# A change to a kernel

A Trainium2 kernel in raw Bass. Each change is traced through the code before it is run; then its result is given, and at the end why.

## The inputs

From the reference program:

~~~python
D_MODEL = 1024
BATCH = 1
SEQ = 1024
DEPTH = 2
DEC_BATCH = 8
DEC_SEQ = 8
PAST_LEN = 8192
PAGE_SIZE = 128
N_AB_LAYERS = (DEPTH + 1) // 2
N_CD_LAYERS = DEPTH // 2
D_A = D_MODEL // 2
CONV_A = 3
N_HEADS_B = 8
NOPE_DIM = 64
ROPE_DIM = 32
V_DIM = 64
Q_RANK = 384
KV_RANK = 256
ROPE_THETA = 10000.0
Q_BLOCK = 128
D_C = D_MODEL // 2
CONV_C = 31
D_D = D_MODEL // 2
G_D = 8
CHUNK = 128
D_FF = ((8 * D_MODEL // 3 + 255) // 256) * 256
D_IN_AB = 3 * D_A + Q_RANK + KV_RANK + ROPE_DIM
D_MIX_AB = D_A + N_HEADS_B * V_DIM
D_IN_CD = 2 * D_C + 2 * D_D
D_MIX_CD = D_C + D_D
EPS = 1e-6
NEG_INF = -1e30
SCALE_B = (NOPE_DIM + ROPE_DIM) ** -0.5
kernel_name = 'hybrid_shortconv_mla_conformer_gmlp_step'
~~~

The reference program's inputs, by name, type and shape:

~~~text
x_prompt: float32 [1, 1024, 1024]
x_sample: float32 [8, 8, 1024]
cache_ckv: float32 [1, 640, 128, 256]
cache_kpe: float32 [1, 640, 128, 32]
state_conv_a: float32 [1, 8, 2, 512]
state_conv_c: float32 [1, 8, 30, 512]
page_table: int32 [8, 64]
c_prompt: float32 [1, 1024]
c_sample: float32 [8, 1024]
w_mod: float32 [2, 1024, 6144]
b_mod: float32 [2, 6144]
norm_mix_pre: float32 [2, 1024]
norm_mix_post: float32 [2, 1024]
norm_ffn_pre: float32 [2, 1024]
norm_ffn_post: float32 [2, 1024]
w_in_ab: float32 [1, 1024, 2208]
conv_a_w: float32 [1, 3, 512]
q_norm: float32 [1, 384]
w_q_up: float32 [1, 384, 768]
kv_norm: float32 [1, 256]
w_kv_up: float32 [1, 256, 1024]
w_out_ab: float32 [1, 1024, 1024]
w_in_cd: float32 [1, 1024, 2048]
conv_c_w: float32 [1, 31, 512]
conv_c_b: float32 [1, 512]
ln_c_g: float32 [1, 512]
ln_c_b: float32 [1, 512]
ln_v_g: float32 [1, 512]
ln_v_b: float32 [1, 512]
w_spatial: float32 [1, 8, 128, 128]
b_spatial: float32 [1, 8, 128]
w_out_cd: float32 [1, 1024, 1024]
w_ffn_gate: float32 [2, 1024, 2816]
w_ffn_up: float32 [2, 1024, 2816]
w_ffn_down: float32 [2, 2816, 1024]
~~~

## The kernel

This version passes the check below. Parts that the changes do not touch are left out, as marked.

~~~python
from contextlib import ExitStack
import numpy as np
import concourse.bass as bass
from concourse import mybir
ALU = mybir.AluOpType
ACT = mybir.ActivationFunctionType
AX = mybir.AxisListType
F32 = mybir.dt.float32
F32R = mybir.dt.float32r
I32 = mybir.dt.int32
ds = bass.ds
P = 128
D = 1024
KD = D // P
NPR = 1024
NB, NT = 8, 8
NSA = NB * NT
T = NPR + NSA
Q = T // 4
DA = 512
KA = DA // P
NH, NOPE, ROPE, VD = 8, 64, 32, 64
QR, KR = 384, 256
QH = NOPE + ROPE
# ... lines 25 to 34 left out
SCALE = float(QH) ** -0.5
NEG = -1e30
G4 = 4
NPAIR = NB // 2
# ... lines 39 to 47 left out
M_SHM, M_SCM, M_GM, M_SHF, M_SCF, M_GF = 0, 8, 16, 24, 32, 40
NM = 48
# ... lines 50 to 127 left out
        ins = pe.matmul(c.ps[32 * q:32 * q + 32, bank, 0:Q], c.ones[:, 0:32], sq[:, q * Q:(q + 1) * Q],
                        start=start, stop=stop, skip_group_check=True)
# ... lines 130 to 132 left out
        ins = pe.matmul(c.ps[:, bank + q, 0:Q], c.first_rows[32 * q:32 * q + 32, :], packed[32 * q:32 * q + 32, :],
                        start=True, stop=True)
# ... lines 135 to 144 left out
        self.computed, self.emptied, self.passed = sems(nc, cm, "computed", "emptied", "passed")
# ... lines 146 to 151 left out
    def hi(self, act, u, turn, n, m=P):
# ... lines 153 to 155 left out
    def lo(self, pool, u, turn, m=P):
# ... lines 157 to 167 left out
    def products(self, pe, u, turn, n, HS, m=P):
# ... lines 169 to 171 left out
def three_pass(pe, ps, bank, w, HS, K, col, m, k0=0, k1=None):
# ... lines 173 to 184 left out
class Units:
    P1 = 4 * KD
    LAST = 48 * (NGRP - 1)
    SEAM = LAST + 4 * KD
    END = SEAM + 48
# ... lines 190 to 213 left out
def stage_tail(c, HS, l, w_out, spill, nxt, out, ring, split, w_ahead):
    nc = c.nc
    Y = c.Y
# ... lines 217 to 221 left out
    with Stage(nc) as cm:
# ... lines 223 to 230 left out
        sg = tile(nc, cm, "sg", [P, T])
# ... lines 232 to 247 left out
        sig_done, gated, hid_hi, hid_lo, y_set, f_squared, f_taken, turned, o_copied = sems(
            nc, cm, "sig_done", "gated", "hid_hi", "hid_lo", "y_set", "f_squared", "f_taken", "turned", "o_copied")
# ... lines 250 to 265 left out
        def bank(n):
            return c.ps[:, n % NB6, 0:Q]
        def qs(q):
            return slice(q * Q, (q + 1) * Q)
# ... lines 270 to 513 left out
        def _(act):
            def to_hi(t, slot, u, turn, done):
                if done is not None:
                    act.wait_ge(computed, done)
                act.wait_ge(w_in[u], 16 * turn + 16)
                act.activation(slots[slot][:, 0, :], raw[u][:, :], ACT.Copy).then_inc(w_hi, 1)
# ... lines 520 to 581 left out
            def scaled_high(q, k):
# ... lines 583 to 586 left out
                t, bias, scale = h_next[k % 4][:, 0:n], c.mod[:, m + shift + k, 0:1], c.mod[:, m + part + k, 0:1]
# ... lines 588 to 672 left out
            with act.Fori(1, NGRP - 1) as i:
                def sigmoids(f):
# ... lines 675 to 732 left out
            def next_high(k):
                layer, part, shift = nxt
                act.wait_ge(h_made, 32 + 24 + k + 1)
                act.activation(HS[:, 0, k, 3 * Q:NPR], h_next[k % 4][:, 0:QP], ACT.Identity,
                               bias=c.mod[:, NM * layer + shift + k, 0:1]).then_inc(h_hi, 1)
# ... lines 738 to 763 left out
        def _(pool):
            def to_lo(t, slot, u):
                pool.wait_ge(w_hi, t + 1)
                pool.tensor_tensor(slots[slot][:, 1, :], raw[u][:, :], slots[slot][:, 0, :].bitcast(F32), ALU.subtract
                                   ).then_inc(w_lo, 1)
# ... lines 769 to 839 left out
        def _(dve):
# ... lines 841 to 879 left out
            def fold(p, q):
                j = 4 * p + q
                dve.wait_ge(x_acc, 4 * j + 3)
                dve.tensor_tensor(x_sum[:, 0:Q], x_sum[:, 0:Q], x_sum[:, Q:2 * Q], ALU.add).then_inc(x_acc, 1)
# ... lines 884 to 1020 left out
            def finish(d, q):
                n = U.close(d, q)
                dve.wait_ge(computed, n + 1)
                dve.tensor_tensor(Y[:, d, qs(q)], Y[:, d, qs(q)], bank(n), ALU.add).then_inc(y_set, 1)
                dve.wait_ge(y_set, 8 * q + d + 1)
                dve.sem_inc(freed_dve, 1)
# ... lines 1027 to 1116 left out
MW = 512
# ... lines 1118 to 1123 left out
        ins = pe.matmul(c.ps[CP * kk:CP * kk + CP, bank, :], c.cpad[:, k0 + kk, :], panel[:, kk, :], start=start, stop=stop,
                        skip_group_check=True)
# ... lines 1126 to 1128 left out
def stage_begin(c, X, spill, x_spilled):
    nc = c.nc
    with Stage(nc) as cm:
# ... lines 1132 to 1144 left out
        square = panel[3][:, 0:D // MW, :].rearrange("p k n -> p (k n)")
# ... lines 1146 to 1175 left out
        def _(sp):
# ... lines 1177 to 1199 left out
        def _(pool):
# ... lines 1201 to 1208 left out
        def _(act):
# ... lines 1210 to 1243 left out
        def _(pe):
# ... lines 1245 to 1299 left out
        def _(dve):
# ... lines 1301 to 1347 left out
FRONT = ([("cq", s) for s in range(3)] + [("ckv", s) for s in range(2)] + [("kpe", 0)]
         + [("gi", 0), ("xa", 0), ("gi", 1), ("xa", 1), ("go", 0), ("gi", 2), ("xa", 2), ("go", 1), ("gi", 3), ("xa", 3),
            ("go", 2), ("go", 3)])
def front_column(t):
    kind, s = FRONT[t]
# ... lines 1353 to 1355 left out
def stage_front(c, HS, ya, cq, ckv, kq, tab, ctok, spill, x_spilled):
# ... lines 1357 to 1360 left out
    NFT = len(FRONT)
    NSL, NBK = 4, 5
    N = 4 * NFT
    NTL = NPR // P + 1
    units = [(t, q) for q in range(4) for t in range(NSL)] + [(t, q) for t in range(NSL, NFT) for q in range(4)]
    at = {u: n for n, u in enumerate(units)}
    by_act = [FRONT[t][0] not in ("xa", "go") for t, q in units]
    freed_count = [sum(b == by_act[n] for b in by_act[:n + 1]) for n in range(N)]
# ... lines 1369 to 1377 left out
    with Stage(nc) as cm:
# ... lines 1379 to 1384 left out
        last_t = tile(nc, cm, "z_last_t", [18, DA])
# ... lines 1386 to 1401 left out
        (p_half, p_copied, p_turned, p_summed, p_set, conv_step, last_set, last_turned, last_out, stored) = sems(
            nc, cm, "p_half", "p_copied", "p_turned", "p_summed", "p_set", "conv_step", "last_set", "last_turned",
            "last_out", "stored")
        block = cm.enter_context(nc.Block())
        def qs(q):
            return slice(q * Q, (q + 1) * Q)
        def bank(n):
            return c.ps[:, n % NBK, 0:Q]
        def wait_free(eng, n):
            eng.wait_ge(freed_act if by_act[n] else freed_dve, freed_count[n])
# ... lines 1412 to 1417 left out
        def _(sp):
# ... lines 1419 to 1461 left out
        def _(pe):
# ... lines 1463 to 1535 left out
        def _(act):
# ... lines 1537 to 1539 left out
            def high(q, k):
                n = Q if q < 3 else QP
                act.wait_ge(h_made, 8 * q + k + 1)
                t, bias, scale = hr[k % 4][:, 0:n], c.mod[:, M_SHM + k, 0:1], c.mod[:, M_SCM + k, 0:1]
                act.activation(HS[:, 0, k, q * Q:q * Q + n], t, ACT.Identity, bias=bias, scale=scale)
                act.activation(t, t, ACT.Identity, bias=bias, scale=scale).then_inc(h_hi, 1)
            def to_hi(t):
                if t >= 4:
                    act.wait_ge(computed, hi_after[t] + 1)
                act.wait_ge(w_in[t % 2], 16 * (t // 2 - 1) + 16)
                act.activation(w[t % NSL][:, 0, :], raw[t % 2][:, :], ACT.Copy).then_inc(w_hi, 1)
            def empty(n):
                t, q = units[n]
                kind, s = FRONT[t]
                act.wait_ge(computed, n + 1)
                if kind in ("cq", "ckv"):
                    width = QR if kind == "cq" else KR
                    if s == 0:
                        dst = ss[kind == "ckv"][:, qs(q)]
                    else:
# ... lines 1560 to 1564 left out
                        dst = sq[m % 2]
                    act.activation(dst, bank(n), ACT.Square, scale=width ** -0.5).then_inc(squared, 1)
                    dst = (cq if kind == "cq" else ckv)[:, s, qs(q)]
# ... lines 1568 to 1586 left out
            def copy_tokens(t):
# ... lines 1588 to 1591 left out
                dst = ct[t % 2][:, :] if t < NTL - 1 else ctok[:, :]
# ... lines 1593 to 1620 left out
        def _(pool):
# ... lines 1622 to 1626 left out
            def to_lo(t):
                pool.wait_ge(w_hi, t - 1)
                pool.tensor_tensor(w[t % NSL][:, 1, :], raw[t % 2][:, :], w[t % NSL][:, 0, :].bitcast(F32), ALU.subtract
                                   ).then_inc(w_lo, 1)
            def add(n):
# ... lines 1632 to 1636 left out
                acc = ss[t == 4][:, qs(q)]
# ... lines 1638 to 1651 left out
        def _(dve):
# ... lines 1653 to 1680 left out
            def invert(j):
                r = ss[j // 4][:, qs(j % 4)]
                dve.wait_ge(rooted, j + 1)
                dve.reciprocal(r, r).then_inc(inverse, 1)
# ... lines 1685 to 1698 left out
            def conv(j):
                step = Link(dve, conv_step, STEPS * j)
                yj = ya[:, j, :]
                def tap(n):
                    m = R_CA + KA * n + j
                    return c.par[:, 1, m:m + 1]
# ... lines 1705 to 1718 left out
            def empty(n):
                t, q = units[n]
                kind, s = FRONT[t]
# ... lines 1722 to 1775 left out
def stage_attention(c, cq, ckv, kq, tab, yb, qlat, qpe):
    nc = c.nc
    NQ = NPR // P
    NU = NH * NQ
    NP2 = NU // 2
    with Stage(nc) as cm:
# ... lines 1782 to 1812 left out
        def _(sp):
# ... lines 1814 to 1820 left out
        def _(pe):
# ... lines 1822 to 1914 left out
        def _(act):
# ... lines 1916 to 1954 left out
        def _(dve):
# ... lines 1956 to 1992 left out
            def invert(u):
                s = st[u % 4]
                dve.wait_ge(exped, u + 1)
                dve.reciprocal(s[:, 3:4], s[:, 2:3]).then_inc(inverted, 1)
# ... lines 1997 to 2007 left out
        def _(pool):
# ... lines 2009 to 2015 left out
            for r in range(4):
                pool.tensor_copy(qpe[32 * r:32 * r + 32, :, :, :],
                                 qa[64:96, :, NPR:T].rearrange("p h (b t) -> p b h t", b=NB)).then_inc(qpe_set, 1)
# ... lines 2019 to 2024 left out
def stage_paged(c, ckv, kq, ctok, qlat, qpe, yb, ring, w_next):
# ... lines 2026 to 2031 left out
    with Stage(nc) as cm:
# ... lines 2033 to 2042 left out
        acc = tile(nc, cm, "acc_all", [P, NPAIR, KR])
# ... lines 2044 to 2050 left out
        w_hi, w_lo = sems(nc, cm, "w_hi", "w_lo")
# ... lines 2052 to 2070 left out
        def _(sp):
# ... lines 2072 to 2074 left out
        def _(pool):
            for g in range(G):
                if g - NPB - 2 in AHEAD:
                    t = AHEAD.index(g - NPB - 2)
                    pool.wait_ge(w_hi, t + 1)
                    pool.tensor_tensor(ring[1][:, t, 1, :], ring[0][t][:, :], ring[1][:, t, 0, :].bitcast(F32), ALU.subtract
                                       ).then_inc(w_lo, 1)
# ... lines 2082 to 2098 left out
        def _(pe):
# ... lines 2100 to 2123 left out
            def scores(g):
# ... lines 2125 to 2137 left out
                for j in range(2):
                    for r in range(2):
                        rows = slice(64 * r, 64 * r + 64)
# ... lines 2141 to 2206 left out
        def _(act):
            def copy_t(g):
# ... lines 2209 to 2214 left out
                act.activation(kT[u][:, :, :].rearrange("p e n -> p (e n)"), KT_, ACT.Copy).then_inc(ct_act, 1)
            def copy_p(g):
# ... lines 2217 to 2220 left out
                act.activation(pt[u][:, :], PT_, ACT.Copy).then_inc(pt_set, 1)
# ... lines 2222 to 2231 left out
            for i in range(NPAIR):
                act.activation(own_p[:, i, :], own[:, i * NSA:(i + 1) * NSA], ACT.Exp, bias=own_b[:, i:i + 1],
                               scale=SCALE, accum_out=ls[:, i:i + 1]).then_inc(own_exped, 1)
            act.wait_ge(own_turned, 1)
            act.activation(own_pt[:, :, :].rearrange("p i r -> p (i r)"), ownT, ACT.Copy).then_inc(own_copied, 1)
            copy_t(0)
            copy_t(1)
            for g in range(G):
# ... lines 2240 to 2243 left out
                if g in AHEAD:
                    t = AHEAD.index(g)
                    act.wait_ge(w_in[t], 16)
                    act.activation(ring[1][:, t, 0, :], ring[0][t][:, :], ACT.Copy).then_inc(w_hi, 1)
        @block.vector
        def _(dve):
# ... lines 2250 to 2255 left out
            def maxes(g):
# ... lines 2257 to 2263 left out
                dve.tensor_scalar(mx[u][:, 1:2], mx[u][:, 0:1], -SCALE, None, ALU.mult).then_inc(biased, 1)
# ... lines 2265 to 2309 left out
                                      c.ps[:, 5 + k, :].rearrange("p (b h t) -> p h b t", b=NB, h=NH))
            ins.then_inc(o_copied, 1)
            dve.wait_ge(y_made, 1)
            for e in range(2):
                dve.tensor_copy(yb[64 * e:64 * e + 64, :, NPR:T],
                                c.ps[64 * e:64 * e + 64, e, 0:4 * NSA].rearrange("p (k t) -> p k t", k=4)
# ... lines 2316 to 2321 stand in the diff
TOKENS = [NTL - 1] + list(range(NTL - 1))
# ... lines 2323 to 2331 stand in the diff
    w_d = c.w_in_cd[0]
# ... lines 2333 to 2373 stand in the diff
    with Stage(nc) as cm:
        vn = tile(nc, cm, "v_tok", [P, NTL, DA])
        wmT = tile(nc, cm, "w_sp_t", [P, GD, P])
        wms = tile(nc, cm, "w_sp_s", [NSA, GD, NSA])
        bias = tile(nc, cm, "b_sp", [P, KA, P])
        zl = tile(nc, cm, "glu_3", [P, T])
        pacc = [tile(nc, cm, f"conv_part{u}", [P, T]) for u in range(2)]
        prod = [tile(nc, cm, f"tap_product{u}", [P, T]) for u in range(2)]
        zs = tile(nc, cm, "glu_hist_s", [P, NB, H0 + NT])
        last = tile(nc, cm, "glu_last", [P, KA, H0 + NSA])
        last_t = tile(nc, cm, "glu_last_t", [H0 + NSA, DA])
        stats = tile(nc, cm, "stats", [P, NTL, 6])
        mv = tile(nc, cm, "mean_var", [P, NTL, 2])
        rstd, nmr = mv[:, :, 1], mv[:, :, 0]
        Y = c.Y
        z = [Y[:, KA + j, :] for j in range(3)] + [zl[:, :]]
        gb = Y[0:NSA, KD - 1, 0:2 * DA].rearrange("p (a d) -> p a d", a=2)
# ... lines 2391 to 2397 stand in the diff
            nc, cm, "w_hi", "w_lo", "computed", "freed_act", "freed_dve", "conv_step", "prod_made", "pool_added", "y_set",
            "zs_set", "last_set", "windowed", "s_reduced", "sp_in", "w_turned", "w_masked", "rep_made", "rep_set",
            "bias_set")
        (v_stats, v_aggr, v_root, v_inv, v_norm, vs_step, stored, v_stored, last_turned, last_out, y_stored, cleared) = sems(
            nc, cm, "v_stats", "v_aggr", "v_root", "v_inv", "v_norm", "vs_step", "stored", "v_stored", "last_turned",
            "last_out", "y_stored", "cleared")
        (ln_added, ln_meant, centred, squared, ln_folded, ln_var, ln_root, ln_inv, ln_scaled, sig_done, shifted, yc_set, c_hi,
         c_lo, d_hi, d_lo) = sems(
# ... lines 2406 to 2408 left out
        def qs(q):
            return slice(q * Q, (q + 1) * Q)
        def four(ap):
            return ap.rearrange("p (k n) -> p k n", k=KA)
        def bank(n):
            return c.ps[:, n % NBK, :]
        def wait_free(eng, n):
            eng.wait_ge(freed_act if by_act[n] else freed_dve, freed_count[n])
        def z_ready(eng, j, q=3):
            eng.wait_ge(freed_dve, freed_count[at["a", j, q]])
# ... lines 2419 to 2433 stand in the diff
                if t >= 2:
                    sp.wait_ge(w_lo, t - 1)
                if t < len(CD_TILES):
                    kind, j = CD_TILES[t]
                    src = w_cols(w_d, CD_COLUMN[kind] + j * P)
                else:
                    src = w_cols(w_next, (t - len(CD_TILES)) * P)
# ... lines 2441 to 2450 left out
            sp.dma_start(c.new_c_s[0, :, 0:H0 - NT, :], c.state_conv_c[0, :, NT:H0, :]).then_inc(stored, 16)
# ... lines 2452 to 2457 left out
            sp.wait_ge(last_out, 1)
            sp.dma_start(c.new_c_p[0, 0], last_t[0:H0, :]).then_inc(stored, 16)
            for b in range(NB):
                sp.dma_start(c.new_c_s[0, b, H0 - NT:H0, :], last_t[H0 + b * NT:H0 + (b + 1) * NT, :]).then_inc(stored, 16)
# ... lines 2462 to 2466 left out
        def _(pe):
            def weights(slot, half, k):
                return wall[:, slot, half, k * P:(k + 1) * P]
            def columns(n):
                kind, j, q = CD_UNITS[n]
                t = CD_TILES.index((kind, j))
                pe.wait_ge(w_lo, t + 1)
# ... lines 2474 to 2477 left out
                ins.then_inc(computed, 1)
            def tokens(n):
                t = CD_UNITS[n][1]
                r = rows[t]
                pe.wait_ge(w_lo, 3 * KA)
# ... lines 2483 to 2487 left out
                ins.then_inc(computed, 1)
            def spatial(n):
                t = CD_UNITS[n][1]
                r = rows[t]
                pe.wait_ge(v_norm, TOKENS.index(t) + 1)
# ... lines 2493 to 2499 left out
                ins.then_inc(computed, 1)
            def turn_spatial(h):
                pe.wait_ge(sp_in, 16 * (GD + 3))
                if h:
                    pe.wait_ge(w_masked, 1)
                for g in range(4):
                    ins = pe.transpose(c.ps[:, 5, g * P:(g + 1) * P], wn[:, 4 * h + g, :], c.ident)
                ins.then_inc(w_turned, 1)
# ... lines 2508 to 2511 left out
            def row_sums():
                pe.wait_ge(rep_set, 1)
                for g in range(GD):
                    e = VD * (g % 2)
                    ins = pe.matmul(c.ps[e:e + VD, 5, (g // 2) * P:(g // 2 + 1) * P], c.ones[:, 0:VD], wmT[:, g, :],
                                    start=True, stop=True)
                ins.then_inc(rep_made, 1)
            def turn_last():
                pe.wait_ge(last_set, KA)
                pe.wait_ge(bias_set, KA)
# ... lines 2522 to 2557 stand in the diff
                        spatial(n)
                    else:
                        columns(n)
        @block.scalar
        def _(act):
            def to_hi(t):
                if t >= 4:
                    act.wait_ge(computed, hi_after[t] + 1)
# ... lines 2566 to 2584 stand in the diff
                    act.wait_ge(windowed, CONVC * j)
                act.activation(zs[:, :, 0:H0], c.stc[:, j, :].rearrange("p (b k) -> p b k", k=H0), ACT.Copy)
                act.activation(zs[:, :, H0:H0 + NT], samples(z[j]), ACT.Copy).then_inc(zs_set, 1)
                act.activation(last[:, j, :], z[j][:, NPR - H0:T], ACT.Copy).then_inc(last_set, 1)
            def window_tap(m):
                j, k = m // CONVC, m % CONVC
                if k == 0:
                    act.wait_ge(zs_set, j + 1)
                    if j >= 1:
                        act.wait_ge(s_reduced, j)
# ... lines 2595 to 2597 left out
            def gate(n):
                _, j, q = CD_UNITS[n]
                act.wait_ge(computed, n + 1)
                act.activation(z[j][:, qs(q)], bank(n)[:, 0:Q], ACT.Sigmoid).then_inc(freed_act, 1)
            def root(i):
# ... lines 2603 to 2605 left out
                act.activation(rstd[0:r, t:t + 1], rstd[0:r, t:t + 1], ACT.Sqrt, bias=c.eps[0:r, 0:1]).then_inc(v_root, 1)
            def normalise(i):
                t = TOKENS[i]
                r = rows[t]
                act.wait_ge(v_inv, 2 * i + 2)
                if t in (0, 1):
                    act.wait_ge(w_turned, 2)
                if 4 <= t < 8:
                    act.wait_ge(s_reduced, KA)
                act.activation(vn[0:r, t, :], bank(NV + i)[0:r], ACT.Identity, bias=nmr[0:r, t:t + 1],
# ... lines 2616 to 2649 stand in the diff
                if n == 2:
                    to_hi(2)
                    to_hi(3)
                for j in range(KA):
                    if n == 8 * j + 8:
                        history(j)
                kind = CD_UNITS[n][0]
                if kind == "g":
                    gate(n)
                for m in range(products_by(n - 1), products_by(n)):
                    product(m)
                    if kind == "v" and m == products_by(n - 1):
                        if n > NV:
                            normalise(n - NV - 1)
                        root(n - NV)
                for m in range(windows_by(n - 1), windows_by(n)):
                    window_tap(m)
# ... lines 2667 to 2696 stand in the diff
            def to_lo(t):
                pool.wait_ge(w_hi, t + 1)
# ... lines 2699 to 2756 stand in the diff
                j, d, h = steps[m]
                if j == 0:
                    z_ready(dve, 0, 2 * h + 1)
                    if d >= 1:
                        dve.wait_ge(conv_step, m)
                else:
                    if d == 0:
# ... lines 2764 to 2770 stand in the diff
                if d == 0:
                    cb = c.par[:, 1, R_CB + j:R_CB + j + 1]
                    ins = dve.tensor_scalar(acc, src, tap(j, d), cb, ALU.mult, ALU.add)
                else:
                    ins = dve.scalar_tensor_tensor(out=acc, in0=src, scalar=tap(j, d), in1=acc, op0=ALU.mult, op1=ALU.add)
# ... lines 2776 to 2784 stand in the diff
                dve.tensor_reduce(y, window, AX.X, ALU.add).then_inc(s_reduced, 1)
            def stat(i):
                t = TOKENS[i]
                r = rows[t]
                dve.wait_ge(computed, NV + i + 1)
                dve.bn_stats(stats[0:r, t, :], bank(NV + i)[0:r]).then_inc(v_stats, 1)
                dve.wait_ge(v_stats, i + 1)
                dve.bn_aggr(mv[0:r, t, :], stats[0:r, t, :]).then_inc(v_aggr, 1)
            def invert(i):
                t = TOKENS[i]
                r = rows[t]
                dve.wait_ge(v_root, i + 1)
                dve.reciprocal(rstd[0:r, t:t + 1], rstd[0:r, t:t + 1]).then_inc(v_inv, 1)
                dve.wait_ge(v_inv, 2 * i + 1)
                dve.tensor_scalar(nmr[0:r, t:t + 1], nmr[0:r, t:t + 1], rstd[0:r, t:t + 1], -1.0, ALU.mult, ALU.mult
                                  ).then_inc(v_inv, 1)
# ... lines 2801 to 2806 left out
            def mask(h):
                dve.wait_ge(w_turned, h + 1)
                for g in range(4):
                    ins = dve.tensor_tensor(wmT[:, 4 * h + g, :], c.ps[:, 5, g * P:(g + 1) * P], c.tril, ALU.mult)
                ins.then_inc(w_masked, 1)
# ... lines 2812 to 2824 left out
            def spatial(n):
                t = CD_UNITS[n][1]
                dve.wait_ge(computed, n + 1)
                if n == NS:
                    dve.wait_ge(y_set, 3)
# ... lines 2830 to 2843 left out
                ins.then_inc(freed_dve, 1)
            def take_a(n):
                _, j, q = CD_UNITS[n]
                dve.wait_ge(computed, n + 1)
                dve.wait_ge(freed_act, freed_count[at["g", j, q]])
                dve.tensor_tensor(z[j][:, qs(q)], bank(n)[:, 0:Q], z[j][:, qs(q)], ALU.mult).then_inc(freed_dve, 1)
            def take_u(n):
                _, s, q = CD_UNITS[n]
# ... lines 2852 to 2909 stand in the diff
                    gated(GATED[n])
                if kind == "u":
                    take_u(n)
                if n in LOW_D:
# ... lines 2914 to 2919 stand in the diff
    spill = nc.dram_tensor("x_spill", (P, KD, T), F32).ap()
    with ExitStack() as cm:
        c.ps = cm.enter_context(nc.psum_tensor("ps", [P, 8, 512], F32))
        c.cst = tile(nc, cm, "cst", [P, NC])
        c.ones = tile(nc, cm, "ones", [P, P])
        c.eps = tile(nc, cm, "eps", [P, 1])
# ... lines 2926 to 2931 left out
        c.Y = tile(nc, cm, "Y", [P, KD, T])
# ... lines 2933 to 2940 left out
        c.fold = c.cst[0:18, C_FOLD:C_FOLD + 9]
# ... lines 2942 to 2945 left out
        with ExitStack() as sc:
# ... lines 2947 to 2949 left out
            with ExitStack() as fr:
# ... lines 2951 to 2957 left out
                HS = tile(nc, fr, "HS_in", [P, 2, KD, T], F32R, side="right")
# ... lines 2959 to 2967 left out
        HS = tile(nc, cm, "HS", [P, 2, KD, T], F32R, side="right")
# ... lines 2969 to 3017 left out
~~~

## The check

Each version is built for the chip and then run in the instruction-level simulator with its race detector on. The run must end, and the outputs must be finite and agree with the reference within bounds. A version can fail by a data race, a semaphore race, a deadlock, NaN or inf, wrong values, a read of memory that it has not written, or a refusal by the build. The simulator fills memory that was never written with NaN and refuses most reads of bytes that still belong to an earlier tile.

## Change 1, to the kernel above

~~~diff
--- before.py
+++ after.py
@@ -2316,6 +2316,7 @@
                                 ).then_inc(y_copied, 1)
 CD_SLOT = (0, 3, 2, 1)
 CD_AHEAD = 5
+CD_ORDER = (2, 3, 0, 1)
 CD_TILES = [(kind, j) for j in range(KA) for kind in ("g", "a")] + [("v", s) for s in CD_SLOT] + [("u", s) for s in CD_SLOT]
 CD_COLUMN = {"a": 0, "g": DA, "u": 2 * DA, "v": 3 * DA}
 NTL = NPR // P + 1
@@ -2323,9 +2324,9 @@
 CD_UNITS = ([(kind, 0, q) for q in range(4) for kind in ("g", "a")]
             + [(kind, j, q) for j in range(1, KA) for kind in ("g", "a") for q in range(4)]
             + [("v", t, 0) for t in TOKENS] + [("s", t, 0) for t in TOKENS]
-            + [("u", s, q) for q in range(4) for s in ((0, 3, 2, 1) if q < 3 else (0, 1, 3, 2))])
+            + [("u", s, q) for q in CD_ORDER for s in ((0, 3, 2, 1) if q != CD_ORDER[3] else (0, 1, 3, 2))])
 CD_AT = {u: n for n, u in enumerate(CD_UNITS)}
-TAPS_P = (8, 10, 13, 16)
+TAPS_P = (10, 12, 12, 13)
 TAPS_V = tuple(CONVC - n for n in TAPS_P)
 def stage_cd(c, HS, ring, w_next):
     nc = c.nc
@@ -2333,41 +2334,54 @@
     H0 = CONVC - 1
     NBK = 5
     N = len(CD_UNITS)
-    NV, NU = CD_AT["v", TOKENS[0], 0], CD_AT["u", 0, 0]
+    NV, NU = CD_AT["v", TOKENS[0], 0], CD_AT["u", 0, CD_ORDER[0]]
     NS = CD_AT["s", TOKENS[0], 0]
     at = CD_AT
     by_act = [u[0] in ("g", "v") for u in CD_UNITS]
     freed_count = [sum(b == by_act[n] for b in by_act[:n + 1]) for n in range(N)]
     HALF = NPR // 2
     steps = [(0, d, h) for h in range(2) for d in range(TAPS_V[0])]
-    steps += [(j, d, h) for j in range(1, KA) for d in range(TAPS_V[j]) for h in range(2)]
-    products = [(j, i) for j in range(KA) for i in range(TAPS_P[j])]
+    steps += [(j, d, h) for j in (1, 2) for d in range(TAPS_V[j]) for h in range(2)]
+    steps += [(3, d, h) for h in (1, 0) for d in range(TAPS_V[3])]
+    products = [(0, i, h) for h in (0, 1) for i in range(TAPS_P[0])]
+    products += [(j, i, None) for j in (1, 2) for i in range(TAPS_P[j])]
+    products += [(3, i, h) for h in (1, 0) for i in range(TAPS_P[3])]
     steps_of = [2 * sum(TAPS_V[:j]) for j in range(KA + 1)]
-    adds_of = [sum(TAPS_P[:j]) - j for j in range(KA + 1)]
+    steps_mid = steps_of[3] + TAPS_V[3]
+    adds_before = [sum(i > 0 for _, i, _ in products[:m]) for m in range(len(products) + 1)]
+    adds_mid = adds_before[len(products) - TAPS_P[3]]
+    adds_all = adds_before[-1]
     raw, wall = ring
     rows = {t: P if t < NTL - 1 else NSA for t in range(NTL)}
     def last_use(t):
         kind, j = CD_TILES[t]
-        return NS - 1 if kind == "v" else at[kind, j, 3]
+        return NS - 1 if kind == "v" else at[kind, j, CD_ORDER[3] if kind == "u" else 3]
     hi_after = {t: last_use(t - 4) for t in range(4, len(CD_TILES) + 1)}
     hi_after[len(CD_TILES) + 1] = last_use(len(CD_TILES) - 1)
     hi_slot = {t: hi_after[t] if t < 12 else NS for t in range(4, len(CD_TILES))}
     def slot(t):
         return CD_SLOT[t % 4] if t < len(CD_TILES) else t - len(CD_TILES)
-    def last_u(q):
-        return NU + KA * q + KA - 1
+    def last_u(i):
+        return NU + KA * i + KA - 1
     def steps_by(n):
         if n < 16:
             return max(0, min(steps_of[1], 4 * (n - 3)))
         if n < NV:
-            return min(steps_of[2], steps_of[1] + 4 * (n - 15)) + max(0, 3 * (n - 25))
-        return min(steps_of[4], steps_of[2] + 18 + 16 * (n - NV + 1) // 3)
+            return steps_of[1] + 59 * (n - 15) // 16
+        return min(steps_of[4], steps_of[1] + 59 + 53 * (n - NV + 1) // 9)
     def products_by(n):
         if n < 16:
-            return max(0, n - 7)
+            return max(0, min(20, 2 * (n - 4)))
         if n < NV:
-            return n - 7
-        return min(len(products), NV - 8 + (24 * (n - NV + 1) + 8) // 9)
+            return 20 + 17 * (n - 15) // 16
+        k = n - NV + 1
+        return 37 + 7 * k // 3 if k <= 3 else min(len(products), 44 + 26 * (k - 3) // 6)
+    def adds_of(j):
+        return adds_before[products.index((j, 0, None if j in (1, 2) else j // 3))]
+    def piece(m):
+        j, i, h = products[m]
+        d = TAPS_V[j] + i
+        return d, HALF if h == 1 else d, HALF if h == 0 else NPR
     def windows_by(n):
         j = min(KA - 1, n // 8 - 1)
         return CONVC * j + min(CONVC, (8 if j == KA - 1 else 6) * (n - 8 * j - 7)) if n >= 8 else 0
@@ -2391,7 +2405,7 @@
         vs = Y[0:NSA, KD - 1, 0:DA]
         wn = vn[:, 0:2, :].rearrange("p t (g s) -> p (t g) s", s=P)
         window = vn[:, 4:8, :].rearrange("p t d -> p (t d)")[:, 0:NSA * CONVC].rearrange("p (b t k) -> p b t k", b=NB, t=NT)
-        ysum = prod[0]
+        ysum = pacc[0]
         w_in = sems(nc, cm, "w_in0", "w_in1")
         (w_hi, w_lo, computed, freed_act, freed_dve, conv_step, prod_made, pool_added, y_set, zs_set, last_set, windowed,
          s_reduced, sp_in, w_turned, w_masked, rep_made, rep_set, bias_set) = sems(
@@ -2419,15 +2433,16 @@
         def tap(j, d):
             m = KA * (H0 - d) + j
             return c.par[:, 2, m:m + 1]
-        MEAN = {NU + 2 + 2 * q: q for q in range(4)}
-        VAR = {NU + 4 + 2 * q: q for q in range(4)}
-        SCALE = {NU + n: q for q, n in enumerate((5, 7, 12, 13))}
-        GATED = {NU + n: q for q, n in enumerate((9, 11, 15))}
-        LOW_D = {NU + n: q for q, n in enumerate((6, 13, 15))}
-        squares = [pacc[0][:, :], pacc[1][:, :], zl[:, :], pacc[0][:, :]]
+        MEAN = {NS: 0, NS + 4: 1, NU + 1: 2, NU + 3: 3}
+        VAR = {NS + 7: 0, NU: 1, NU + 5: 2, NU + 7: 3}
+        CENTRE = {NS: 0, NS + 4: 1, NU + 2: 2, NU + 4: 3}
+        SCALE = {NU + 1: 0, NU + 3: 1, NU + 7: 2, NU + 9: 3}
+        GATED = {NU + 5: 0, NU + 8: 1, NU + 12: 2}
+        LOW_D = {NU + 6: 0, NU + 10: 1, NU + 14: 2}
+        squares = [prod[0][:, :], pacc[1][:, :], zl[:, :], prod[0][:, :]]
         sigmoids = [vn[:, :, :].rearrange("p t d -> p (t d)")[:, q * T:(q + 1) * T] for q in range(4)]
-        END = N + 3
-        TURN_AT = 16
+        TURN = {16: 0, 21: 1}
+        REPEAT_AT, ROW_SUMS_AT, LAST_AT, LAST_OUT_AT = 26, 30, NV + 4, NV + 6
         @block.sync
         def _(sp):
             def load(t):
@@ -2522,36 +2537,63 @@
                 for k in range(KA):
                     ins = pe.transpose(c.ps[0:H0 + NSA, 5, k * P:(k + 1) * P], last[:, k, :], c.ident)
                 ins.then_inc(last_turned, 1)
-            def mean(q):
-                pe.wait_ge(ln_added, q + 3)
-                if q == 0:
+            def token_half(n, half):
+                t = CD_UNITS[n][1]
+                r = rows[t]
+                for k in range(KD):
+                    for i, (a, e) in enumerate(((0, 0), (1, 0), (0, 1))):
+                        ins = pe.matmul(bank(n)[0:r, half * 2 * P:(half + 1) * 2 * P].rearrange("p (s n) -> p s n", s=2),
+                                        HS[:, e, k, t * P:t * P + r], wall[:, 2 * half:2 * half + 2, a, k * P:(k + 1) * P],
+                                        start=(k == 0 and i == 0), stop=(k == KD - 1 and i == 2))
+                return ins
+            def first_tokens():
+                wait_free(pe, NV - NBK)
+                wait_free(pe, NV + 1 - NBK)
+                pe.wait_ge(w_lo, 3 * KA - 1)
+                token_half(NV, 1)
+                token_half(NV + 1, 1)
+                pe.wait_ge(w_lo, 3 * KA)
+                token_half(NV, 0).then_inc(computed, 1)
+                token_half(NV + 1, 0).then_inc(computed, 1)
+            def mean(i):
+                q = CD_ORDER[i]
+                pe.wait_ge(ln_added, 2 if q >= 2 else 4)
+                pe.wait_ge(y_set, 4 if q >= 2 else 5)
+                if q == 3:
+                    pe.wait_ge(s_reduced, KA)
+                if i == 0:
                     pe.wait_ge(last_out, 1)
                 else:
-                    pe.wait_ge(centred, q)
-                pe.matmul(c.ps[:, 5, 0:Q], c.ones[:, :], ysum[:, qs(q)], start=True, stop=True).then_inc(ln_meant, 1)
-            def variance(q):
-                pe.wait_ge(ln_folded, 2 * q + 2)
-                if q >= 2:
-                    pe.wait_ge(ln_root, q - 1)
-                pe.matmul(c.ps[:, 6 + q % 2, 0:Q], c.ones[:, :], squares[q][:, 0:Q], start=True, stop=True).then_inc(ln_var, 1)
+                    pe.wait_ge(centred, i)
+                pe.matmul(c.ps[:, 5, 0:Q], c.ones[:, :], ysum[:, qs(q)], start=True, stop=False)
+                pe.matmul(c.ps[:, 5, 0:Q], c.ones[:, :], Y[:, 3, qs(q)], start=False, stop=True).then_inc(ln_meant, 1)
+            def variance(i):
+                pe.wait_ge(ln_folded, 2 * i + 2)
+                if i < 2:
+                    pe.wait_ge(y_set, 4 + i)
+                else:
+                    pe.wait_ge(ln_root, i - 1)
+                pe.matmul(c.ps[:, 7 - i % 2, 0:Q], c.ones[:, :], squares[i][:, 0:Q], start=True, stop=True).then_inc(ln_var, 1)
             pe.sem_inc(computed, CD_AHEAD)
-            for n in range(CD_AHEAD, END):
-                if n in (TURN_AT, TURN_AT + 3):
-                    turn_spatial((n - TURN_AT) // 3)
-                if n == TURN_AT + 6:
+            for n in range(CD_AHEAD, N):
+                if n in TURN:
+                    turn_spatial(TURN[n])
+                if n == REPEAT_AT:
                     repeat_rows()
-                if n == TURN_AT + 9:
+                if n == ROW_SUMS_AT:
                     row_sums()
-                if n == NS:
+                if n == LAST_AT:
                     turn_last()
                 if n in MEAN:
                     mean(MEAN[n])
                 if n in VAR:
                     variance(VAR[n])
-                if n < N:
+                kind = CD_UNITS[n][0]
+                if n == NV:
+                    first_tokens()
+                elif n != NV + 1:
                     if n >= NBK:
                         wait_free(pe, n - NBK)
-                    kind = CD_UNITS[n][0]
                     if kind == "v":
                         tokens(n)
                     elif kind == "s":
@@ -2566,19 +2608,19 @@
                 act.wait_ge(w_in[t % 2], 16 * (t // 2))
                 act.activation(wall[:, slot(t), 0, :], raw[t % 2][:, :], ACT.Copy).then_inc(w_hi, 1)
             def product(m):
-                j, i = products[m]
-                d = TAPS_V[j] + i
-                z_ready(act, j)
+                j, i, h = products[m]
+                d, lo, hi = piece(m)
+                z_ready(act, j, 1 if j == 0 and h == 0 else 3)
                 if i == 0:
                     if j >= 2:
                         act.wait_ge(y_set, j - 1)
                     dst = pacc[j % 2]
                 else:
-                    a = adds_of[j] + i - 1
+                    a = adds_before[m]
                     if a >= 2:
                         act.wait_ge(pool_added, a - 1)
                     dst = prod[a % 2]
-                act.activation(dst[:, d:NPR], z[j][:, 0:NPR - d], ACT.Copy, scale=tap(j, d)).then_inc(prod_made, 1)
+                act.activation(dst[:, lo:hi], z[j][:, lo - d:hi - d], ACT.Copy, scale=tap(j, d)).then_inc(prod_made, 1)
             def history(j):
                 z_ready(act, j)
                 if j >= 1:
@@ -2616,34 +2658,41 @@
                                scale=rstd[0:r, t:t + 1]).then_inc(v_norm, 1)
                 act.wait_ge(v_norm, i + 1)
                 act.sem_inc(freed_act, 1)
-            def square(q):
-                act.wait_ge(centred, q + 1)
-                if q == 3:
+            def square(i):
+                act.wait_ge(centred, i + 1)
+                if i == 0:
+                    act.wait_ge(pool_added, adds_all)
+                if i == 1:
+                    act.wait_ge(y_set, 5)
+                if i == 3:
                     act.wait_ge(ln_var, 1)
-                act.activation(four(squares[q]), Y[:, 0:KA, qs(q)], ACT.Square).then_inc(squared, 1)
-            def ln_sqrt(q):
-                act.wait_ge(ln_var, q + 1)
-                act.activation(prod[1][:, qs(q)], c.ps[:, 6 + q % 2, 0:Q], ACT.Sqrt, bias=c.eps[:, 0:1], scale=1.0 / DA
+                act.activation(four(squares[i]), Y[:, 0:KA, qs(CD_ORDER[i])], ACT.Square).then_inc(squared, 1)
+            def ln_sqrt(i):
+                act.wait_ge(ln_var, i + 1)
+                act.activation(prod[1][:, qs(i)], c.ps[:, 7 - i % 2, 0:Q], ACT.Sqrt, bias=c.eps[:, 0:1], scale=1.0 / DA
                                ).then_inc(ln_root, 1)
-            def silu(q):
-                act.wait_ge(ln_scaled, q + 1)
+            def silu(i):
+                q = CD_ORDER[i]
+                act.wait_ge(ln_scaled, i + 1)
                 act.wait_ge(computed, NU)
-                sg = four(sigmoids[q])
+                sg = four(sigmoids[i])
                 for k in range(KA):
                     g, b = c.par[:, 1, R_LG + k:R_LG + k + 1], c.par[:, 1, R_LB + k:R_LB + k + 1]
                     act.activation(sg[:, k, :], Y[:, k, qs(q)], ACT.Sigmoid, bias=b, scale=g).then_inc(sig_done, 1)
                 for k in range(KA):
                     g, b = c.par[:, 1, R_LG + k:R_LG + k + 1], c.par[:, 1, R_LB + k:R_LB + k + 1]
                     if k == 0:
-                        act.wait_ge(sig_done, KA * q + KA)
+                        act.wait_ge(sig_done, KA * i + KA)
                     act.activation(Y[:, k, qs(q)], Y[:, k, qs(q)], ACT.Identity, bias=b, scale=g).then_inc(shifted, 1)
-            def high_d(q):
-                act.wait_ge(computed, last_u(q) + 1)
-                act.wait_ge(freed_dve, freed_count[last_u(q)])
+            def high_d(i):
+                q = CD_ORDER[i]
+                act.wait_ge(computed, last_u(i) + 1)
+                act.wait_ge(freed_dve, freed_count[last_u(i)])
                 act.activation(HS[:, 0, KA:KD, qs(q)], Y[:, KA:KD, qs(q)], ACT.Copy).then_inc(d_hi, 1)
-            def high_c(q):
-                act.wait_ge(computed, last_u(q) + 1)
-                act.wait_ge(yc_set, q + 1)
+            def high_c(i):
+                q = CD_ORDER[i]
+                act.wait_ge(computed, last_u(i) + 1)
+                act.wait_ge(yc_set, i + 1)
                 act.activation(HS[:, 0, 0:KA, qs(q)], Y[:, 0:KA, qs(q)], ACT.Copy).then_inc(c_hi, 1)
             act.sem_inc(w_hi, 2)
             for n in range(NU):
@@ -2667,30 +2716,33 @@
                 if n == NS:
                     to_hi(12)
                     normalise(NTL - 1)
-                for t in range(4, len(CD_TILES)):
-                    if hi_slot[t] == n and t != 12:
+                for t in range(4, 12):
+                    if hi_slot[t] == n:
                         to_hi(t)
+            to_hi(13)
             square(0)
+            square(1)
+            to_hi(14)
+            to_hi(15)
             ln_sqrt(0)
-            square(1)
+            ln_sqrt(1)
+            silu(0)
+            square(2)
             high_d(0)
-            ln_sqrt(1)
-            square(2)
-            silu(0)
+            silu(1)
             square(3)
-            silu(1)
+            high_c(0)
             ln_sqrt(2)
             ln_sqrt(3)
             high_d(1)
-            high_c(0)
+            high_c(1)
+            silu(2)
             high_d(2)
-            silu(2)
             to_hi(len(CD_TILES))
-            high_c(1)
             silu(3)
+            high_c(2)
             to_hi(len(CD_TILES) + 1)
             high_d(3)
-            high_c(2)
             high_c(3)
         @block.gpsimd
         def _(pool):
@@ -2699,58 +2751,62 @@
                 pool.tensor_tensor(wall[:, slot(t), 1, :], raw[t % 2][:, :], wall[:, slot(t), 0, :].bitcast(F32), ALU.subtract
                                    ).then_inc(w_lo, 1)
             def add(m):
-                j, i = products[m]
+                j, i, _ = products[m]
                 if i == 0:
                     return
-                d, a = TAPS_V[j] + i, adds_of[j] + i - 1
+                _, lo, hi = piece(m)
+                a = adds_before[m]
                 pool.wait_ge(prod_made, m + 1)
                 if a >= 1:
                     pool.wait_ge(pool_added, a)
-                acc = pacc[j % 2][:, d:NPR]
-                pool.tensor_tensor(acc, acc, prod[a % 2][:, d:NPR], ALU.add).then_inc(pool_added, 1)
+                acc = pacc[j % 2][:, lo:hi]
+                pool.tensor_tensor(acc, acc, prod[a % 2][:, lo:hi], ALU.add).then_inc(pool_added, 1)
             def fold(q):
                 pool.wait_ge(squared, q + 1)
                 s = squares[q]
                 pool.tensor_tensor(s[:, 0:2 * Q], s[:, 0:2 * Q], s[:, 2 * Q:4 * Q], ALU.add).then_inc(ln_folded, 1)
                 pool.wait_ge(ln_folded, 2 * q + 1)
                 pool.tensor_tensor(s[:, 0:Q], s[:, 0:Q], s[:, Q:2 * Q], ALU.add).then_inc(ln_folded, 1)
-            def low_c(q):
-                pool.wait_ge(c_hi, q + 1)
+            def low_c(i):
+                q = CD_ORDER[i]
+                pool.wait_ge(c_hi, i + 1)
                 pool.tensor_tensor(HS[:, 1, 0:KA, qs(q)], Y[:, 0:KA, qs(q)], HS[:, 0, 0:KA, qs(q)].bitcast(F32), ALU.subtract
                                    ).then_inc(c_lo, 1)
             for u in range(2):
                 pool.memset(pacc[u][:, 0:TAPS_V[u]], 0.0).then_inc(cleared, 1)
-            def sum_three():
-                pool.wait_ge(pool_added, adds_of[KA])
-                pool.wait_ge(s_reduced, KA)
-                pool.wait_ge(y_set, 2)
-                pool.tensor_tensor(ysum[:, :], Y[:, 0, :], Y[:, 1, :], ALU.add).then_inc(ln_added, 1)
-                pool.wait_ge(ln_added, 1)
+            def sum_three(h):
+                e = slice(HALF, T) if h else slice(0, HALF)
                 pool.wait_ge(y_set, 3)
-                pool.tensor_tensor(ysum[:, :], ysum[:, :], Y[:, 2, :], ALU.add).then_inc(ln_added, 1)
+                pool.wait_ge(s_reduced, 3)
+                pool.tensor_tensor(ysum[:, e], Y[:, 0, e], Y[:, 1, e], ALU.add).then_inc(ln_added, 1)
+                pool.wait_ge(ln_added, 1 if h else 3)
+                pool.tensor_tensor(ysum[:, e], ysum[:, e], Y[:, 2, e], ALU.add).then_inc(ln_added, 1)
             pool.sem_inc(w_lo, 2)
             to_lo(2)
-            to_lo(3)
-            for n in range(NU):
+            for n in range(NS):
                 for m in range(products_by(n - 1), products_by(n)):
                     add(m)
-                for t in range(4, len(CD_TILES)):
+                if n == 6:
+                    to_lo(3)
+                for t in range(4, 12):
                     if hi_slot[t] == n:
                         to_lo(t)
-                        if t == 13:
-                            sum_three()
-            pool.wait_ge(ln_added, 2)
-            pool.wait_ge(y_set, 4)
-            for q in range(4):
-                pool.tensor_tensor(ysum[:, qs(q)], ysum[:, qs(q)], Y[:, 3, qs(q)], ALU.add).then_inc(ln_added, 1)
-            for q in range(4):
-                fold(q)
+                if n == NV + 5:
+                    sum_three(1)
+            sum_three(0)
+            to_lo(12)
+            to_lo(13)
+            fold(0)
+            fold(1)
+            to_lo(14)
+            to_lo(15)
+            fold(2)
+            fold(3)
             low_c(0)
             low_c(1)
             to_lo(len(CD_TILES))
             to_lo(len(CD_TILES) + 1)
             low_c(2)
-            low_c(3)
         @block.vector
         def _(dve):
             def step(m):
@@ -2764,7 +2820,7 @@
                         z_ready(dve, j)
                         dve.wait_ge(y_set, j)
                     else:
-                        dve.wait_ge(conv_step, m - 1)
+                        dve.wait_ge(conv_step, m if j == 3 else m - 1)
                 o0 = d if h == 0 else 0
                 acc = c.ps[:, 6 + h, o0:HALF]
                 src = z[j][:, h * HALF + o0 - d:(h + 1) * HALF - d]
@@ -2776,9 +2832,14 @@
                 ins.then_inc(conv_step, 1)
             def finish(j):
                 dve.wait_ge(conv_step, steps_of[j + 1])
-                dve.wait_ge(pool_added, adds_of[j + 1])
+                dve.wait_ge(pool_added, adds_of(j + 1))
                 dve.tensor_tensor(Y[:, j, 0:NPR].rearrange("p (h n) -> p h n", h=2), c.ps[:, 6:8, :],
                                   pacc[j % 2][:, 0:NPR].rearrange("p (h n) -> p h n", h=2), ALU.add).then_inc(y_set, 1)
+            def finish_half(h):
+                e = slice(h * HALF, (h + 1) * HALF)
+                dve.wait_ge(conv_step, steps_mid if h else steps_of[4])
+                dve.wait_ge(pool_added, adds_mid if h else adds_all)
+                dve.tensor_tensor(Y[:, 3, e], c.ps[:, 6 + h, :], pacc[1][:, e], ALU.add).then_inc(y_set, 1)
             def reduce(j):
                 dve.wait_ge(windowed, CONVC * j + CONVC)
                 y = samples(Y[:, j, :])
@@ -2852,58 +2913,73 @@
                 dve.wait_ge(computed, n + 1)
                 dve.wait_ge(freed_dve, freed_count[NU - 1])
                 dve.tensor_tensor(Y[:, KA + s, qs(q)], bank(n)[:, 0:Q], Y[:, KA + s, qs(q)], ALU.mult).then_inc(freed_dve, 1)
-            def centre(q):
-                dve.wait_ge(ln_meant, q + 1)
+            def centre(i):
+                q = CD_ORDER[i]
+                dve.wait_ge(ln_meant, i + 1)
                 m = c.ps[:, 5, 0:Q].unsqueeze(1).broadcast_to([P, KA, Q])
                 dve.scalar_tensor_tensor(out=Y[:, 0:KA, qs(q)], in0=m, scalar=-1.0 / DA, in1=Y[:, 0:KA, qs(q)],
                                          op0=ALU.mult, op1=ALU.add).then_inc(centred, 1)
-            def scale(q):
-                r = prod[1][:, qs(q)]
-                dve.wait_ge(ln_root, q + 1)
+            def scale(i):
+                q = CD_ORDER[i]
+                r = prod[1][:, qs(i)]
+                dve.wait_ge(ln_root, i + 1)
                 dve.reciprocal(r, r).then_inc(ln_inv, 1)
-                dve.wait_ge(ln_inv, q + 1)
-                dve.wait_ge(squared, q + 1)
+                dve.wait_ge(ln_inv, i + 1)
+                dve.wait_ge(squared, i + 1)
                 dve.tensor_tensor(Y[:, 0:KA, qs(q)], Y[:, 0:KA, qs(q)], r.unsqueeze(1).broadcast_to([P, KA, Q]), ALU.mult
                                   ).then_inc(ln_scaled, 1)
-            def gated(q):
-                dve.wait_ge(shifted, KA * q + KA)
-                dve.tensor_tensor(Y[:, 0:KA, qs(q)], Y[:, 0:KA, qs(q)], four(sigmoids[q]), ALU.mult).then_inc(yc_set, 1)
-            def low_d(q):
-                dve.wait_ge(d_hi, q + 1)
+            def gated(i):
+                q = CD_ORDER[i]
+                dve.wait_ge(shifted, KA * i + KA)
+                dve.tensor_tensor(Y[:, 0:KA, qs(q)], Y[:, 0:KA, qs(q)], four(sigmoids[i]), ALU.mult).then_inc(yc_set, 1)
+            def low_d(i):
+                q = CD_ORDER[i]
+                dve.wait_ge(d_hi, i + 1)
                 dve.tensor_tensor(HS[:, 1, KA:KD, qs(q)], Y[:, KA:KD, qs(q)], HS[:, 0, KA:KD, qs(q)].bitcast(F32), ALU.subtract
                                   ).then_inc(d_lo, 1)
+            def low_c(i):
+                q = CD_ORDER[i]
+                dve.wait_ge(c_hi, i + 1)
+                dve.tensor_tensor(HS[:, 1, 0:KA, qs(q)], Y[:, 0:KA, qs(q)], HS[:, 0, 0:KA, qs(q)].bitcast(F32), ALU.subtract
+                                  ).then_inc(d_lo, 1)
             for n in range(N):
-                if n in (TURN_AT, TURN_AT + 3):
-                    mask((n - TURN_AT) // 3)
-                if n == TURN_AT + 6:
+                if n in TURN:
+                    mask(TURN[n])
+                if n == REPEAT_AT:
                     set_rows()
-                if n == TURN_AT + 9:
+                if n == ROW_SUMS_AT:
                     row_bias()
                 for j in range(KA):
-                    if n == 8 * j + (14 if j < KA - 1 else 13):
+                    if n == (8 * j + 14 if j < KA - 1 else NV + 4):
                         reduce(j)
+                kind = CD_UNITS[n][0]
+                if kind == "v" and n > NV:
+                    invert(n - NV - 1)
                 for m in range(steps_by(n - 1), steps_by(n)):
                     step(m)
-                    if m + 1 in steps_of:
+                    if m + 1 in steps_of[1:3]:
                         finish(steps_of.index(m + 1) - 1)
-                kind = CD_UNITS[n][0]
                 if kind == "v":
-                    if n > NV:
-                        invert(n - NV - 1)
                     if n == NV + 3:
                         sample_rows()
                     stat(n - NV)
+                if n < NS and steps_by(n - 1) < steps_of[3] <= steps_by(n):
+                    finish(2)
+                if n < NS and steps_by(n - 1) < steps_mid <= steps_by(n):
+                    finish_half(1)
                 if n == NS:
                     invert(NTL - 1)
                 if kind == "a":
                     take_a(n)
+                if n == LAST_OUT_AT:
+                    dve.wait_ge(last_turned, 1)
+                    dve.tensor_copy(last_t[:, :], c.ps[0:H0 + NSA, 5, 0:DA]).then_inc(last_out, 1)
+                if n in CENTRE:
+                    centre(CENTRE[n])
                 if kind == "s":
                     spatial(n)
-                if n == NU - 1:
-                    dve.wait_ge(last_turned, 1)
-                    dve.tensor_copy(last_t[:, :], c.ps[0:H0 + NSA, 5, 0:DA]).then_inc(last_out, 1)
-                if n in MEAN:
-                    centre(MEAN[n])
+                if n == NS + 6:
+                    finish_half(0)
                 if n in SCALE:
                     scale(SCALE[n])
                 if n in GATED:
@@ -2914,6 +2990,7 @@
                     low_d(LOW_D[n])
             gated(3)
             low_d(3)
+            low_c(3)
 def build(nc, a, o):
     c = Core(nc, a, o)
     c.n_phys = a["cache_ckv"].shape[1]
~~~

### Trace

1. Hunks in order.
- `CD_ORDER`: u quarters run 2, 3, 0, 1; `TAPS_P` becomes (10,12,12,13).
- Schedule functions: channel 0 products split by half, channel 3 products and steps by half (half 1 first); new `adds_before`, `piece`; slot counts.
- `ysum` moves from `prod[0]` to `pacc[0]`; `squares` becomes prod0, pacc1, zl, prod0.
- PE: `first_tokens` splits two v units over wall slots; `mean` accumulates two matmuls in bank 5; `variance` uses bank 7 then 6.
- ScalarE: half products, tail reordered, `to_hi(13..15)` moved past the loop.
- Pool: `sum_three` by halves, folds and `to_lo(12..15)` interleaved, `low_c(3)` gone.
- DVE: `finish_half`, earlier invert/reduce/last copy, new `low_c(3)`.

2. Constants. TAPS_V = (21,19,19,18); NV=32, NS=41, NU=50, N=66, Q=272, HALF=512. `steps_of` = 0,42,80,118,154 and `steps_mid`=136. Products: 20+12+12+26=70. Adds: 18+11+11+24=64; `adds_mid`=adds_before[57]=52. `adds_of(1..3)` looks up (1,0,None), (2,0,None), (3,0,1): 18, 29, 40. All keys exist.
`products_by`: n=14 gives 20, n=31 gives 37, n=34 gives 44, n=37 gives 57, n=40 gives 70. `steps_by`: 42 at 14, 101 at 31, 118 at 34, 136 at 37, 154 at 40. Pool stopping its loop at NS loses no add.

3. Unwritten columns in `pacc`? Memsets cover pacc[0] 0:21 and pacc[1] 0:19. j=0 starts at 21, j=1 at 19, j=2 at 19 (0:19 still zero), j=3 at 18 (0:18 still zero). Half 0 writes d:512, half 1 writes 512:1024 from z[512-d:1024-d]. Every column is set before `finish`.

4. Does the half 0 product of channel 0 read z too early? It reads up to column 491; `z_ready(...,1)` covers 0:544. Half 1 waits q=3. Reuse of `prod[a % 2]`: add a-2 is done when `pool_added` reaches a-1, which is the wait. Channels 2 and 3 wait `y_set` 1 and 2 before rewriting pacc[0], pacc[1].

5. Can `finish(1)` block? Step 79 falls at DVE n=26, and the wait is `pool_added` 29, which needs product 31, issued by ScalarE at n=27. ScalarE gate(27) needs PE unit 27, which needs unit 22 freed, done by DVE at 22. PE `repeat_rows` at 26 stands opposite `set_rows`, ahead of the steps. No cycle closes through these. `finish(2)` is at n=34, after `stat(2)` and `invert(1)`; ScalarE's normalise(1) and root(2) need exactly those, then product 43 follows. `finish_half(1)` at 37 needs product 56, issued at ScalarE n=37; `stat(5)` precedes it.

6. Channel 3 on banks 7 and 6: `conv_step` is waited at m for each later step, so each accumulation sees its predecessor; d=0 waits `y_set` 3, so banks 6 and 7 were read. Half 1 finishes after 136 steps, half 0 at n=47 after 154.

7. `first_tokens`. Units 32 and 33 use banks 2 and 3, freed by units 27 and 28, both waited. `w_lo` 11 means tiles 8,9,10, in slots 0,3,2; half 1 uses slots 2 and 3. `w_lo` 12 adds slot 1. Does the second `start=True` in one bank destroy half 1? The Trainium skill's PSUM page says first_mm clears bits over the bank, not data, and half 1 accumulates nothing further. Sums stand. Shapes: out [r,2,128], rhs [128,2,128], r=64 for token tile 8, then 128. `computed` rises to 33 then 34 in order. `to_lo(11)` is at Pool n=31 and depends only on unit 31.

8. Loads: `to_lo(3)` at Pool n=6 precedes `to_lo(4)`; unit 12 is its first user. load(5) needs `w_lo` 4, given at Pool n=6, and ScalarE asks at n=7. `to_hi(14)` needs load(14), hence `to_lo(12)`; Pool reaches that after `sum_three(0)` without needing a square.

9. `ysum` in pacc[0]. `y_set` 3 says finish(2) has read it; channel 3 uses pacc[1] only. `sum_three(1)` writes 512:1088 with `s_reduced` 3 for samples of channels 0..2. Its waits on `ln_added` are 1, then 3. `mean(0)` reads 544:816 under `ln_added` 2, `y_set` 4. q=3 adds `s_reduced` 4. q=0 and 1 require 4 and 5, covering column 512's crossing. `centre(0)` and `centre(1)` write only 544 up, while `sum_three(0)` reads 0:512: disjoint. Bank 5: `last_out` from DVE n=38 precedes mean(0), later means wait `centred`.

10. Squares. prod[0] after `pool_added` 64; pacc[1] after `y_set` 5; zl after `centred` 3, whose mean waited `y_set` 5, so channel 3 steps no longer read it; prod[0] again after `ln_var` 1. prod[1] is overwritten by `ln_sqrt` later on the engine that already waited for all adds; `scale` reads the same `qs(i)`. Variance banks: 7 after `y_set` 4, 6 after 5, reuse after `ln_root` 1 and 2.

11. Tail cycle? PE 48 needs fold(0): ScalarE's loop leaves after normalise(8) and reaches square(0), centred at DVE 41. PE 50 needs fold(1): square(1) needs DVE 45 and 47. PE 51 mean(2) and 53 mean(3) need centred 2 and 3 (DVE 52). PE 55 needs square(2), after silu(0), scaled at DVE 51. DVE 57 scale(2) needs ln_sqrt(2), behind high_d(0) (unit 53), square(3) (DVE 54), high_c(0) (gated(0), DVE 55). PE 57 needs fold(3), also free. DVE 59, 60, 62, 64 need units up to 57, 57, 57, 61. to_hi(16) waits `computed` 63, to_hi(17) 64, matching the (0,1,3,2) last quarter. gated(3) follows silu(3); low_d(3), low_c(3) follow high_d(3), high_c(3). The order is acyclic.

12. HS overwrites: `high_d(i)` and `high_c(i)` wait `last_u(i)`+1, and only quarter q's u units read those columns by then. `low_c(3)` on DVE waits `c_hi` 4 and increments `d_lo`, a semaphore already raised by DVE. Printed lines show no wait on `c_lo` or `d_lo` within the stage.

13. Moved bank 5 jobs: row_sums waits `rep_set`, turn_last waits `bias_set`; reduce(3) at 36 needs windows finished at ScalarE 35; normalise(5) at 38 waits `s_reduced` 4. The bodies of `repeat_rows`, `set_rows` and `sample_rows` are left out.

14. Forecast: no fault found. The riskiest access is `ysum` over pacc[0] with quarters centred while the lower half is still summed; `pe.wait_ge(ln_added, 2 if q >= 2 else 4)` with the `y_set` wait closes it. The tail, ordered by many semaphores, comes out acyclic. A pass is expected.

Verdict before the run: it passes the check (chance of passing: 83 in 100).

### Result

The version passed the check. It also gave the right result on a Trainium2 chip.

## Why change 1 passed

A near version failed with a data race:

~~~text
RaceCondition: Single-core race (core 0)
WRITE(w_ring_6563) without proper synchronization with prior op READ(w_ring_6563) which is PE instruction #13475, but this WRITE is only synchronized with PE instructions through #13400.
Prior Instruction I-18828 :  PE Matmult out=[dt.float32@ps_set+1536:[[4096, 128], [1, 272]]] in=[dt.float32r@HS_12814_set+272:[[17408, 128], [1, 272]], dt.float32r@w_ring_6563_set+3072:[[8192, 128], [1, 128]]] start_tensor_calc=False stop_tensor_calc=False tile_size=(128, 128) tile_position=(0, 0) 
[cut]
~~~

From that version to this one:

~~~diff
--- before.py
+++ after.py
@@ -2787,5 +2787,5 @@
                 for m in range(products_by(n - 1), products_by(n)):
                     add(m)
-                if n == 9:
+                if n == 6:
                     to_lo(3)
                 for t in range(4, 12):
@@ -2953,17 +2953,19 @@
                     if n == (8 * j + 14 if j < KA - 1 else NV + 4):
                         reduce(j)
+                kind = CD_UNITS[n][0]
+                if kind == "v" and n > NV:
+                    invert(n - NV - 1)
                 for m in range(steps_by(n - 1), steps_by(n)):
                     step(m)
-                    if m + 1 in steps_of[1:4]:
+                    if m + 1 in steps_of[1:3]:
                         finish(steps_of.index(m + 1) - 1)
-                    if m + 1 == steps_mid:
-                        finish_half(1)
-                kind = CD_UNITS[n][0]
                 if kind == "v":
-                    if n > NV:
-                        invert(n - NV - 1)
                     if n == NV + 3:
                         sample_rows()
                     stat(n - NV)
+                if n < NS and steps_by(n - 1) < steps_of[3] <= steps_by(n):
+                    finish(2)
+                if n < NS and steps_by(n - 1) < steps_mid <= steps_by(n):
+                    finish_half(1)
                 if n == NS:
                     invert(NTL - 1)
~~~

`w_lo` is only a count. In `columns`, a tile t user waits for `w_lo` at t + 1, so the `to_lo` calls of those tiles must complete in tile order. The riskiest move is `to_lo(3)`, taken from directly after `to_lo(2)` and put in the Pool loop. `hi_slot[4]` = 6 and `hi_slot[5]` = 7, so tiles 4 and 5 are split there. `if n == 6: to_lo(3)` stands ahead of the `hi_slot` loop, keeping the order 2, 3, 4, 5.

In the near version `n == 9` put `to_lo(3)` after both. The fourth increment then came from `to_lo(4)`. PE units 12 to 15, tile 3 ("a", 1), could then pass `pe.wait_ge(w_lo, t + 1)` = 4 before their low half was written; nothing ordered them behind `to_lo(3)`.

The message's read fits: ring offset 3072 is slot 1, half 1, k = 0; HS offset 272 is q = 1; PSUM offset 1536 is bank 3. That is unit 13 (13 % 5 = 3). Unit 63 has the same slot, bank and quarter, but the ordering of its overwrite does not differ between the versions. The write is not named in the lines shown, but `to_lo(3)` at n = 9 is the one that fits: the next low write of slot 1, `to_lo(7)`, follows `to_hi(7)`, which waits for `computed` 16, that is, past unit 15. By the code, `load(5)`, waiting for `w_lo` 4, would also have refilled `raw[1]` before `to_lo(3)` read it, since `to_lo(5)` at n = 7 follows `to_hi(5)`, which waits for that load; the message does not report this. The rule comes from the code's counting waits and the message. The near diff's other hunk is not implicated by the message.

The trace in hindsight. The forecast was right. Step 8 decided it: "`to_lo(3)` at Pool n=6 precedes `to_lo(4)`" is the order whose loss broke the near version, and its `load(5)` clause covers `raw[1]` too. It did not spell out that another tile's increment could meet tile 3's wait. Step 13 rested on the left-out bodies of `repeat_rows`, `set_rows` and `sample_rows`, and step 12 on printed lines alone for `c_lo` and `d_lo`; the pass settles both for the simulator, and the chip gave the right result. Step 14 ranked `ysum` over `pacc[0]` as the riskiest access, and its waits do close it.

To carry over. When a change moves one producer among others that raise the same counting semaphore, list the increments in issue order and check that each waiter's threshold is still met by its own tile's increment.
